# A change to a kernel

A Trainium2 kernel in Tile for eight cores. Each change is traced through the code before it is run; then its result is given, and at the end why.

## The inputs

From the reference program:

~~~python
D_MODEL = 2048
BATCH = 1
SEQ = 256
DEPTH = 1
RMS_EPS = 1e-6
ATTN_HEADS = 16
ATTN_HEAD_DIM = 128
Q_LORA = 512
KV_LORA = 256
IDX_HEADS = 16
IDX_DIM = 64
INDEX_TOPK = 256
Q_BLOCK = 128
SSM_EXPAND = 2
SSM_INNER = SSM_EXPAND * D_MODEL
SSM_HEAD_DIM = 64
SSM_HEADS = SSM_INNER // SSM_HEAD_DIM
SSM_GROUPS = 8
SSM_HEADS_PER_GROUP = SSM_HEADS // SSM_GROUPS
SSM_STATE = 128
SSM_CONV = 4
SSM_CONV_DIM = SSM_INNER + 2 * SSM_GROUPS * SSM_STATE
SSM_CHUNK = 256
PEER_HEADS = 8
PEER_NKEYS = 128
PEER_EXPERTS = PEER_NKEYS * PEER_NKEYS
PEER_KEY_DIM = 128
PEER_TOPK = 16
PEER_BLOCK = 128
IN_WIDTHS = (Q_LORA, KV_LORA, IDX_DIM, IDX_HEADS, SSM_INNER, SSM_CONV_DIM, SSM_HEADS, D_MODEL, D_MODEL)
IN_WIDTH = sum(IN_WIDTHS)
IN_OFFSETS = tuple(int(o) for o in np.cumsum(IN_WIDTHS)[:-1])
kernel_name = "hybrid_dsa_mamba2_peer_block"
~~~

The reference program's inputs, by name, type and shape, before any split over the cores:

~~~text
x: bfloat16 [1, 256, 2048]
g_norm1: bfloat16 [1, 2048]
w_in: bfloat16 [1, 2048, 15248]
g_cq: bfloat16 [1, 512]
g_ckv: bfloat16 [1, 256]
w_uq: bfloat16 [1, 512, 2048]
w_ukv: bfloat16 [1, 256, 4096]
g_qn: bfloat16 [1, 128]
g_kn: bfloat16 [1, 128]
w_iq: bfloat16 [1, 512, 1024]
w_o_attn: bfloat16 [1, 2048, 2048]
conv_w: bfloat16 [1, 4, 6144]
conv_b: bfloat16 [1, 6144]
dt_bias: bfloat16 [1, 64]
a_log: bfloat16 [1, 64]
d_skip: bfloat16 [1, 64]
g_ssm: bfloat16 [1, 4096]
w_o_ssm: bfloat16 [1, 4096, 2048]
w_out: bfloat16 [1, 2048, 2048]
g_norm2: bfloat16 [1, 2048]
w_peer_q: bfloat16 [1, 2048, 2048]
peer_keys: bfloat16 [1, 8, 2, 128, 128]
peer_u: bfloat16 [1, 16384, 2048]
peer_v: bfloat16 [1, 16384, 2048]
~~~

## The kernel

This version passes the check below. Parts that the changes do not touch are left out, as marked.

~~~python
import ml_dtypes
import numpy as np
from concourse import bass, mybir
BF = mybir.dt.bfloat16
F32 = mybir.dt.float32
U32 = mybir.dt.uint32
ALU = mybir.AluOpType
ACT = mybir.ActivationFunctionType
AX = mybir.AxisListType
G8 = [list(range(8))]
EIGHT = ("core_a", "core_b", "hbm")
EPS = 1e-6
NEG = -1.0e30
SENT = -3.0e38
KB = 1024
def input_shard_spec():
    col = (None, None, EIGHT)
    row = (None, EIGHT)
    return {
        "w_uq": col, "w_ukv": col, "w_o_attn": col, "w_o_ssm": col, "w_out": col, "w_peer_q": col,
        "peer_keys": (None, EIGHT, None, None, None),
        "peer_u": (None, EIGHT, None), "peer_v": (None, EIGHT, None),
        "dt_bias": row, "a_log": row, "d_skip": row, "g_ssm": row, "g_norm2": row,
    }
def _tables():
# ... lines 26 to 29 left out
        for tt in range(2):
# ... lines 31 to 39 left out
    fold = np.tile(np.eye(32, dtype=np.float32), (4, 1))
    hm = np.repeat(np.eye(4, dtype=np.float32), 32, axis=0)
    iota = np.tile(np.arange(128, dtype=np.float32), (128, 1))
    const = np.concatenate([fold, hm, iota], axis=1)
    tri = np.where(np.arange(128)[:, None] > np.arange(128)[None, :], NEG, 0.0).astype(np.float32)
    fold8 = np.tile(np.eye(16, dtype=np.float32), (8, 1))
# ... lines 46 to 51 left out
def kernel(tc, ins, outs):
    nc = tc.nc
    V, S, P, T, SY = nc.vector, nc.scalar, nc.gpsimd, nc.tensor, nc.sync
# ... lines 55 to 59 left out
    with tc.manual_schedule(engines={mybir.EngineType.PE, mybir.EngineType.DVE, mybir.EngineType.Activation, mybir.EngineType.Pool}), tc.sbuf_pool(name="small", bufs=1) as sm, tc.sbuf_pool(name="arena", bufs=1) as ar, \
            tc.psum_pool(name="pa", bufs=3) as ppa, tc.psum_pool(name="pf", bufs=5) as ppf:
        def at(shape, dtype, off, name, bufs=1):
            return ar.tile(shape, dtype, name=name, offset=off, bufs=bufs)
        def pa(shape, dtype=F32):
            return ppa.tile(shape, dtype, name="pa", tag="pa")
        def pf(shape, dtype=F32):
            return ppf.tile(shape, dtype, name="pf", tag="pf")
        def allgather(pairs, pattern="R p f -> S p R f", stream=None):
            with tc.collective(replica_groups=G8, shared_outs=[d for d, _ in pairs], sems=1, stream=stream) as cc:
                n = 0
                for d, s in pairs:
                    n += cc.remote_dma_broadcast_einops(d, s, remote_sem=cc.sems[0], repeat=pattern)
                cc.wait_inc(cc.sems[0], n, acquire=[d for d, _ in pairs])
                return cc.last_trigger
        class Region:
            def __init__(self, lo, hi):
                self.cur, self.hi = lo, hi
            def __call__(self, shape, dtype, name, bufs=1):
                n = int(np.prod(shape[1:])) * (4 if dtype in (F32, U32) else 2)
                o = self.cur
                self.cur = o + (n + 31) // 32 * 32 * bufs
                assert self.cur <= self.hi, (name, self.cur, self.hi)
                return at(shape, dtype, o, name, bufs)
        SYNC = mybir.DependencyInfo(mybir.DependencyClass.Sync, mybir.DependencyReason.DATA)
        ORDER = mybir.DependencyInfo(mybir.DependencyClass.NoSync, mybir.DependencyReason.DATA)
        chain = []
        def ld(out, in_, depth=3, behind=None):
            i = SY.dma_start(out=out, in_=in_).ins
            if behind is not None:
                tc.add_manual_dep(i, behind.ins.name, SYNC, reason="behind a send")
            if chain:
                tc.add_manual_dep(i, chain[-1].name, ORDER, reason="load order")
            if len(chain) >= depth:
                tc.add_manual_dep(i, chain[-depth].name, SYNC, reason="load depth")
            chain.append(i)
            return i
        RA = Region(0, 64 * KB)
        RM = Region(152 * KB, 184 * KB)
        WG0 = RA.cur
        RA.cur += 18 * KB
        WG = Region(WG0, WG0 + 18 * KB)
# ... lines 102 to 106 left out
        constb = sm.tile([128, constb_np.shape[1]], BF, name="constb")
        S.dma_start(out=constb[:, 0:256], in_=constb_d[:, 0:256])
# ... lines 109 to 115 left out
        for tt in range(2):
            ld(xt[tt][:], x_d[0, tt * 128:(tt + 1) * 128, :])
        vecs = sm.tile([52, 128], BF, name="vecs")
        S.dma_start(out=vecs[0:16, :], in_=ins["g_norm1"][0, :].rearrange("(k p) -> k p", p=128))
# ... lines 120 to 122 left out
        onesb = sm.tile([128, 1], BF, name="onesb")
        V.memset(onesb[:], 1.0)
        warm = sm.tile([128, 1], BF, name="warm")
        S.activation(warm[:], onesb[:], ACT.Exp)
        mhalf = sm.tile([128, 8], F32, name="mhalf")
        V.memset(mhalf[:], -0.5)
        def wslice(off, per, n):
            return w_in[0, :, bass.ds(pid * per + off, n)].rearrange("(k p) c -> p k c", p=128)
        const = sm.tile([128, const_np.shape[1]], F32, name="const")
# ... lines 132 to 134 left out
        ident = sm.tile([128, 128], F32, name="ident")
        V.tensor_copy(ident[:], identb)
        ident = ident[:]
        ones = sm.tile([128, 128], F32, name="ones")
# ... lines 139 to 149 left out
        g2b = sm.tile([128, 2], BF, name="g2b")
        P.dma_start(out=vecs[46:50, :], in_=ins["g_cq"][0, :].rearrange("(c p) -> c p", p=128))
        P.dma_start(out=vecs[50:52, :], in_=ins["g_ckv"][0, :].rearrange("(c p) -> c p", p=128))
        e1_block = tc.collective(replica_groups=G8, shared_outs=[call[tt][:].rearrange("p (r c) -> p r c", r=8) for tt in range(2)], sems=1)
        e1 = e1_block.__enter__()
        wdt = sm.tile([128, 16, 8], BF, name="wdt")
        hv = sm.tile([8, 2], BF, name="hv")
# ... lines 157 to 176 left out
        percore = sm.tile([128, per_core_np.shape[2]], F32, name="percore")
        pcd = per_core_d[bass.ds(pid, 1), :, :].rearrange("a p f -> (a p) f")
        ld(wdt[:], wslice(11088, 8, 8), depth=4)
        def ldwiq(q, behind=None):
            ld(wiq[:, 2 * q:2 * q + 2, :], ins["w_iq"][0, 256 * q:256 * q + 256, :].rearrange("(k p) c -> p k c", p=128), depth=4, behind=behind)
# ... lines 182 to 190 left out
        ssq = sm.tile([128, 2], F32, name="ssq")
        xb = [[pf([128, 8, 128], BF) for _ in range(2)] for _ in range(2)]
        for tt in range(2):
            for k in range(16):
                T.transpose(xb[tt][k // 8][:, k % 8, :], xt[tt][:, k * 128:(k + 1) * 128], identb)
            if tt == 0:
                T.transpose(gps[:], vecs[0:16, :], identb[0:16, 0:16])
                g1T = sm.tile([128, 16], F32, name="g1T")
# ... lines 199 to 202 left out
        def gmul(k):
            g = g1T[:, k].unsqueeze(2).to_broadcast([128, 8, 106])
            V.tensor_tensor(wgh[:, k], wc[:, k], g, ALU.mult)
            P.tensor_tensor(wgf[:, k], wc[:, k], g, ALU.mult)
        def hts(lo, hi):
            for k in range(lo, hi):
                V.tensor_scalar(hT[:, k, :], xT[:, k, :], g1T[:, k:k + 1], None, ALU.mult)
# ... lines 210 to 218 left out
        vps = pf([128, 52], BF)
        for i, (w, k0) in enumerate(((wgh, 0), (wgh, 8), (wgl, 0), (wgl, 8))):
            for tt in range(2):
                for k in range(k0, k0 + 8):
                    T.matmul(lat[tt][:], lhsT=xT[:, k, tt * 128:(tt + 1) * 128], rhs=w[:, k, :], start=(i == 0 and k == 0), stop=(i == 3 and k == 15))
        ms = sm.tile([128, 2], F32, name="ms")
        V.tensor_scalar(ms[:], ssq[:], 1.0 / 2048, EPS, ALU.mult, ALU.add)
        rst = sm.tile([128, 2], F32, name="rst")
        P.tensor_tensor(rst[:], ms[:], mhalf[:, 0:2], ALU.pow)
        vT = sm.tile([128, 52], F32, name="vT")
        def ccol(i, j):
            return 36 + j if i == 4 else 41 + j if i == 5 else (16 + 4 * j + i if j < 4 else 32 + i)
        def cdiags(*ii, eng=None):
            for i in ii:
                for j in range(4):
                    if eng is None:
                        S.activation(cdiag[:, i, j, :], identb, ACT.Copy, scale=vT[:, ccol(i, j):ccol(i, j) + 1])
                    else:
                        eng.tensor_scalar(cdiag[:, i, j, :], identb, vT[:, ccol(i, j):ccol(i, j) + 1], None, ALU.mult)
        hts(0, 4)
        def htsa(lo, hi):
            for k in range(lo, hi):
                S.activation(hT[:, k, :], xT[:, k, :], ACT.Copy, scale=g1T[:, k:k + 1])
        htsa(11, 13)
        def bcast_diag(col2, eng=None):
            diag = sm.tile([128, 2, 128], F32, name="diag")
            for tt in range(2):
                if eng is None:
                    V.tensor_scalar(diag[:, tt, :], ident, col2[:, tt:tt + 1], None, ALU.mult)
                else:
                    eng.activation(diag[:, tt, :], ident, ACT.Copy, scale=col2[:, tt:tt + 1])
            return diag
        def bcast_mm(diag):
            b = pa([128, 256])
            for tt in range(2):
                T.matmul(b[:, tt * 128:(tt + 1) * 128], lhsT=ones, rhs=diag[:, tt, :], start=True, stop=True)
            return b
        for tt in range(2):
            gate_e1 = V.tensor_scalar(cm[tt][:], lat[tt][:], rst[:, tt:tt + 1], None, ALU.mult)
        call8 = [call[tt][:].rearrange("p (r c) -> p r c", r=8) for tt in range(2)]
        e1.wait_inc(e1.sems[0], sum(e1.remote_dma_broadcast_einops(call8[tt], cm[tt][:], remote_sem=e1.sems[0], repeat="R p f -> S p R f") for tt in range(2)), acquire=call8)
        e1_block.__exit__(None, None, None)
        dg = bcast_diag(rst, S)
# ... lines 262 to 301 left out
        def uload(j, behind=None):
            un[j] = at([128, 4, 512], BF, int(nat[j] * KB), f"un{j}")
            for g in range(4):
                ld(un[j][32 * g:32 * g + 32], ins["peer_u"][0, j * 128:(j + 1) * 128, 512 * g:512 * g + 512].rearrange("(m k) d -> k m d", k=32),
                   depth=8, behind=behind)
        def utrans(*jj):
            for j in jj:
                uT[j] = at([128, 8, 128, 2], BF, int((nat[j - 1] if j else 28) * KB), f"uT{j}")
                src = un[j][:].rearrange("p m d -> p (m d)").bitcast(U32).rearrange("p (m h b i) -> p m b h i", m=4, h=2, b=8)
                dst = uT[j][:].rearrange("p b e z -> p (b e z)").bitcast(U32).rearrange("p (b m k) -> p m b k", b=8, m=4)
                for m in range(4):
                    V.transpose(dst[:, m], src[:, m])
# ... lines 314 to 316 left out
        for q in range(2):
            ld(woa[:, 8 * q:8 * q + 8, :], ins["w_o_attn"][0, 1024 * q:1024 * q + 1024, :].rearrange("(k p) c -> p k c", p=128), depth=8 if q == 0 else 5)
        def proj(i, lo=0, hi=16, b=None):
            if b is None:
                b = pf([128, 256])
            for k in range(lo, hi):
                lw = wbc[i - 4][:, k, :] if i >= 4 else wxs[i // 2][:, k, (i % 2) * 128:(i % 2 + 1) * 128]
                T.matmul(b[:], lhsT=lw, rhs=hT[:, k, :], start=(k == 0), stop=(k == 15))
            return b
        def cin(i, b):
            V.tensor_tensor(cins[i][:, 3:259], b[:], rstb[:], ALU.mult)
        def conv(i):
            c = pf([128, 256])
            for j in range(4):
                T.matmul(c[:], lhsT=cdiag[:, i, j, :], rhs=cins[i][:, j:j + 256], start=(j == 0), stop=(j == 3))
            return c
        def silu(i, c):
            cc = ccol(i, 4)
            S.activation(bct[:, i - 4, :] if i >= 4 else xsT[:, i, :], c[:], ACT.Silu, bias=vT[:, cc:cc + 1])
        def table(func):
            S.activation(warm[:], onesb[:], func)
        def cqscale(cc, hi=True, lo=True):
            d, g, b = (cqT, gqc, cqp[cc // 2][:, cc % 2, :]) if cc < 4 else (ckT, gkc, ckp[:, cc - 4, :])
            c = cc % 4
            if hi:
                S.activation(d[0][:, c, :], b, ACT.Copy, scale=g[:, c:c + 1])
            if lo:
                V.scalar_tensor_tensor(d[1][:, c, :], b, g[:, c:c + 1], d[0][:, c, :], ALU.mult, ALU.subtract)
        def ctrans(c0):
            b = (pf if c0 < 512 else pa)([128, 2, 256])
            for c in range(2):
                for tt in range(2):
                    T.transpose(b[:, c, tt * 128:(tt + 1) * 128], call[tt][:, c0 + c * 128:c0 + (c + 1) * 128], ident)
            return b
        p0 = proj(0)
        rbp = bcast_mm(dg)
        rstb = sm.tile([128, 256], F32, name="rstb")
# ... lines 354 to 356 left out
        dtk = sm.tile([128, 2, 8], F32, name="dtk")
        for tt in range(2):
            for k in range(16):
                T.matmul(dtp[:, tt, :], lhsT=hT[:, k, tt * 128:(tt + 1) * 128], rhs=wdt[:, k, :], start=(k == 0), stop=(k == 15))
        for tt in range(2):
            V.tensor_scalar(dtk[:, tt, :], dtp[:, tt, :], rst[:, tt:tt + 1], None, ALU.mult)
        cdiags(0, eng=V)
        ssc = sm.tile([128, 2, 2], F32, name="ssc")
        cj = RA([128, 512], BF, "cj")
        rsc = sm.tile([128, 2], F32, name="rsc")
        epsr = sm.tile([128, 2, 4], F32, name="epsr")
        WG = Region(WG0, WG0 + 18 * KB)
# ... lines 369 to 375 left out
        for tt in range(2):
# ... lines 377 to 385 left out
        for tt in range(2):
            T.transpose(kxp[:, tt * 128:(tt + 1) * 128], kx2[tt][:].rearrange("p a c -> p (a c)"), ident)
        dtt = pf([8, 256])
        for tt in range(2):
            T.transpose(dtt[:, tt * 128:(tt + 1) * 128], dtk[:, tt, :], ident)
        wb = pa([128, 16])
        for tt in range(2):
            T.matmul(wb[:], lhsT=selx[:, tt, :], rhs=call[tt][:, 832:848], start=(tt == 0), stop=(tt == 1))
        hvf = sm.tile([8, 4], F32, name="hvf")
# ... lines 395 to 400 left out
        wm = sm.tile([128, 2, 2, 4], F32, name="wm")
        w4 = sm.tile([128, 4], F32, name="w4")
        for z in range(2):
            V.tensor_tensor(wm[:, z], wb[:].rearrange("p (g a z) -> p z g a", g=2, a=4)[:, z], hm.unsqueeze(1).to_broadcast([128, 2, 4]), ALU.mult)
        V.tensor_reduce(w4[:], wm[:].rearrange("p z g a -> p (z g) a"), AX.X, ALU.add)
        qb = pa([128, 8, 32])
        for h in range(8):
# ... lines 408 to 418 left out
        S.activation(dcm[:, 2, :], dcm[:, 2, :], ACT.Exp, scale=-1.0)
        P.tensor_scalar(dcm[:, 3, :], dcm[:, 1, :], hvf[:, 0:1], 0.0, ALU.add, ALU.max)
        nat[6], nat[7] = wuqo, RA.cur / KB
        rls = [RA([128, 256], F32, f"rl{i}") for i in range(2)] + [at([128, 256], F32, (128 + i) * KB, f"rl{2 + i}") for i in range(2)]
        def ilogits(i):
            z, g = i // 2, i % 2
            b = pa([128, 256])
            for n, (a, kk) in enumerate(((0, 0), (1, 0), (0, 1))):
                T.matmul(b[:], lhsT=qiT[a][64 * z:64 * z + 64, 4 * g:4 * g + 4, :].rearrange("p h q -> p (h q)"), rhs=kxT[kk][64 * z:64 * z + 64, :], start=(n == 0), stop=(n == 2))
            V.tensor_scalar(rls[i][:], b[:], 0.0, w4[:, i:i + 1], ALU.max, ALU.mult)
# ... lines 429 to 437 left out
        c1 = conv(1)
        P.tensor_tensor(rls[0][:], rls[0][:], rls[1][:], ALU.add)
        V.tensor_tensor(rls[2][:], rls[2][:], rls[3][:], ALU.add)
        V.tensor_tensor(rls[0][:], rls[0][:], rls[2][:], ALU.add)
        S.activation(dcm[:, 2, :], dcm[:, 2, :], ACT.Ln, bias=1.0)
        table(ACT.Silu)
# ... lines 444 to 451 left out
        m8 = sm.tile([32, 8], F32, name="m8")
        V.scalar_tensor_tensor(work[:], nonc, NEG, scp[:], ALU.mult, ALU.add)
        proj(2, 8, 16, p2)
        P.tensor_tensor(dcm[:, 0, :], dcm[:, 2, :], dcm[:, 3, :], ALU.add)
        P.tensor_scalar(dcm[:, 2, :], dcm[:, 0, :], hvf[:, 2:3], -1.0, ALU.mult, ALU.mult)
        def topk():
            for _ in range(8):
                V.max(m8[:], work[:])
                yield
                V.match_replace(work[:], m8[:], work[:], SENT)
                yield
        tk = topk()
        def step(n=1):
            for _ in range(n):
                next(tk, None)
# ... lines 467 to 472 left out
        step(1)
        V.tensor_tensor_scan(dcm[:, 1, :], dcm[:, 4, :], dcm[:, 2, :], 0.0, ALU.mult, ALU.add)
        V.tensor_copy(dch[0:8, :], dcm[:, 1, :])
        P.tensor_tensor(dcm[:, 2, :], dcm[:, 1, :], dch[0:8, :], ALU.subtract)
# ... lines 477 to 495 left out
        for tt in range(2):
            for w in range(2):
                T.transpose(dps[:, tt, w, :], dcm[:, w, tt * 128:(tt + 1) * 128], ident[0:8, 0:8])
        dct = sm.tile([128, 2, 2, 8], F32, name="dct")
# ... lines 500 to 503 left out
        for tt in range(2):
# ... lines 505 to 508 left out
        for tt in range(2):
# ... lines 510 to 515 left out
        mall = sm.tile([128, 2, 256], BF, name="mall")
        allgather([(mall[:, tt, :], m01[16 * tt:16 * tt + 16, :]) for tt in range(2)], "R p f -> S (R p) f")
        V.tensor_scalar(rsc[:], ssc[:, 1], EPS, None, ALU.add)
        P.tensor_tensor(rsc[:], rsc[:], mhalf[:, 0:2], ALU.pow)
        for w in range(2):
            V.tensor_scalar(epsr[:, :, 2 * w:2 * w + 2], ssc[:, w].unsqueeze(2).to_broadcast([128, 2, 2]), EPS, EPS * EPS, ALU.mult, ALU.add)
        c0b = sm.tile([128, 8], F32, name="c0b")
        dif = at([128, 2, 8, 128], F32, 128 * KB, "dif")
# ... lines 524 to 537 left out
        cbp = pf([128, 3, 128])
        for i, (s, t) in enumerate(((0, 0), (1, 1), (0, 1))):
            T.matmul(cbp[:, i, :], lhsT=bct[:, 0, s * 128:(s + 1) * 128], rhs=bct[:, 1, t * 128:(t + 1) * 128], start=True, stop=True)
        cbs = RM([128, 3, 128], BF, "cbs")
        S.copy(cbs[:], cbp[:])
        ex = sm.tile([128, 2, 8], F32, name="ex")
# ... lines 544 to 546 left out
        gq = sm.tile([128, 128], F32, name="gq")
        V.tensor_scalar(gq[:], rv["g_qn"], 128.0 ** -0.5, None, ALU.mult)
        V.tensor_tensor(ex[:, 0, :], ex[:, 0, :], dct[:, 0, 0, :], ALU.mult)
        ss8 = sm.tile([128, 2, 4], F32, name="ss8")
# ... lines 551 to 553 left out
        rs8 = sm.tile([128, 2, 4], F32, name="rs8")
# ... lines 555 to 569 left out
        def qkss(tt, qp, kp):
            for j in range(2):
                S.activation(cj[:, 0:128], qp[:, j, :], ACT.Square, accum_out=ss8[:, tt, j:j + 1], scale=128.0 ** -0.5)
            for j in range(2):
                S.activation(cj[:, 0:128], kp[:, j, 0, :], ACT.Square, accum_out=ss8[:, tt, 2 + j:3 + j], scale=128.0 ** -0.5)
            S.activation(vv[:, tt], kp[:, :, 1, :], ACT.Copy, scale=rsc[:, tt:tt + 1])
            V.tensor_tensor(rs8[:, tt, :], ss8[:, tt, :], epsr[:, tt, :], ALU.add)
            P.tensor_tensor(rs8[:, tt, :], rs8[:, tt, :], mhalf[:, 0:4], ALU.pow)
        def qknorm(tt, qp, kp):
            for j in range(2):
                V.scalar_tensor_tensor(qkn[tt][:, j, :], qp[:, j, :], rs8[:, tt, j:j + 1], gq[:], ALU.mult, ALU.mult)
            for j in range(2):
                V.scalar_tensor_tensor(qkn[tt][:, 2 + j, :], kp[:, j, 0, :], rs8[:, tt, 2 + j:3 + j], rv["g_kn"], ALU.mult, ALU.mult)
# ... lines 583 to 593 left out
        def zproj(tt, lo=0, hi=16, zp=None):
            if zp is None:
                zp = pf([128, 512])
            for k in range(lo, hi):
                T.matmul(zp[:], lhsT=hT[:, k, tt * 128:(tt + 1) * 128], rhs=wz[k // 8][:, k % 8, :], start=(k == 0), stop=(k == 15))
            return zp
        def zgate(tt, zp):
            S.activation(z2[tt][:], zp[:], ACT.Silu, scale=rst[:, tt:tt + 1])
        thg = at([128, 4, 256], F32, 60 * KB, "thg")
        def gate(i, lo=0, hi=16, b=None):
            if b is None:
                b = pf([128, 256])
            for k in range(lo, hi):
                T.matmul(b[:], lhsT=wg[i // 2][:, k, (i % 2) * 128:(i % 2 + 1) * 128], rhs=hT[:, k, :], start=(k == 0), stop=(k == 15))
            return b
        def gtanh(i, b):
            V.tensor_tensor(thg[:, i, :], b[:], rstb[:], ALU.mult)
            S.activation(thg[:, i, :], thg[:, i, :], ACT.Tanh, scale=0.5)
        qkT = [RA([128, 4, 256], BF, f"qkT{i}") for i in range(2)]
        assert RA.cur <= 60 * KB, RA.cur / KB
        def qkt(w):
            b = pa([128, 2, 256])
            for j in range(2):
                for tt in range(2):
                    T.transpose(b[:, j, tt * 128:(tt + 1) * 128], qkn[tt][:, 2 * w + j, :], ident)
            S.copy(qkT[0][:, 2 * w:2 * w + 2, :], b[:])
            V.tensor_tensor(qkT[1][:, 2 * w:2 * w + 2, :], b[:], qkT[0][:, 2 * w:2 * w + 2, :], ALU.subtract)
        ssy = sm.tile([128, 2], F32, name="ssy")
        RZ = Region(128 * KB, 136 * KB)
        y2 = [RZ([128, 512], F32, f"y2_{tt}") for tt in range(2)]
        yj = RZ([128, 512], F32, "yj")
        msy = sm.tile([128, 2], F32, name="msy")
        rsy = sm.tile([128, 2], F32, name="rsy")
        RY = Region(cdiag0, cdiag0 + 6 * KB)
        ysT = [RY([128, 4, 128], BF, f"ysT{tt}") for tt in range(2)]
        yns = [RY([128, 512], BF, f"yn{tt}") for tt in range(2)]
        def yout(tt):
            yp = pf([128, 512])
            for h in range(8):
                T.matmul(yp[:, h * 64:(h + 1) * 64], lhsT=wd[tt][:, h, :], rhs=xdt[tt][:, h, :], start=(h == 0), stop=False)
            T.matmul(yp[:], lhsT=identb, rhs=xd[tt][:].rearrange("p h e -> p (h e)"), start=False, stop=True)
            return yp
        def ysq(tt):
            S.activation(yj[:], y2[tt][:], ACT.Square, accum_out=ssy[:, tt:tt + 1])
        def ypow(tt):
            V.tensor_scalar(msy[:, tt:tt + 1], ssy[:, tt:tt + 1], 1.0 / 512, EPS, ALU.mult, ALU.add)
            P.tensor_tensor(rsy[:, tt:tt + 1], msy[:, tt:tt + 1], mhalf[:, 0:1], ALU.pow)
        def ynorm(tt):
            V.scalar_tensor_tensor(yns[tt][:], y2[tt][:], rsy[:, tt:tt + 1], rv["g_ssm"], ALU.mult, ALU.mult)
        def ytrans(tt):
            b = pf([128, 4, 128], BF)
            for c in range(4):
                T.transpose(b[:, c, :], yns[tt][:, c * 128:(c + 1) * 128], identb)
            return S.copy(ysT[tt][:], b[:])
        atT = sm.tile([128, 2, 256], BF, name="atT")
        lg = [at([128, 2, 256], F32, qkn0 + tt * 2 * KB, f"lg{tt}") for tt in range(2)]
        pb = [at([128, 2, 256], BF, WG0 + (10 + tt) * KB, f"pb{tt}") for tt in range(2)]
        mx = [sm.tile([128, 3, 2], F32, name=f"mx{tt}") for tt in range(2)]
        def attout(tt):
            pT = at([128, 2, 2, 128], BF, WG0 + (8 + tt) * KB, f"pT{tt}")
            tb = pa([128, 2, 2, 128], BF)
            for j in range(2):
                for st in range(tt + 1):
                    T.transpose(tb[:, j, st, :], pb[tt][:, j, st * 128:(st + 1) * 128], identb)
            S.copy(pT[:, :, 0:tt + 1, :], tb[:, :, 0:tt + 1, :])
            return pT
        def attout2(tt, pT):
            ob = pa([128, 2, 128])
            for j in range(2):
                for st in range(tt + 1):
                    T.matmul(ob[:, j, :], lhsT=vv[:, st, j, :], rhs=pT[:, j, st, :], start=(st == 0), stop=(st == tt))
            return S.copy(atT[:, :, tt * 128:(tt + 1) * 128], ob[:])
        zp0 = zproj(0)
        qkss(1, *qk1)
        utrans(0)
        xtok = [RM([128, 8, 64], BF, f"xtok{st}") for st in range(2)]
        xdt = [at([128, 8, 64], BF, (140 + st) * KB, f"xdt{st}") for st in range(3)]
# ... lines 671 to 681 left out
        keys = sm.tile([128, 2, 128], BF, name="keys")
# ... lines 683 to 686 left out
        sall = at([128, 8, 2, 4, 128], BF, 12 * KB, "sall")
        with tc.collective(replica_groups=G8, shared_outs=[aall[:], sall[:, :, 0], sall[:, :, 1]], sems=3, stream="m") as cc:
            def e3a():
                n = cc.remote_dma_broadcast_einops(aall[:], atT[:].rearrange("p j t -> p (j t)"), remote_sem=cc.sems[2], repeat="R p f -> S p R f")
                cc.wait_inc(cc.sems[2], n, acquire=[aall[:]])
            def e3(tt):
                n = cc.remote_dma_broadcast_einops(sall[:, :, tt].rearrange("p r c t -> p r (c t)"), ysT[tt][:].rearrange("p c t -> p (c t)"),
                                                   remote_sem=cc.sems[tt], repeat="R p f -> S p R f")
                cc.wait_inc(cc.sems[tt], n, acquire=[sall[:, :, tt]])
            table(ACT.Silu)
            zgate(0, zp0)
# ... lines 698 to 704 left out
            for tt in range(2):
                sl = 128 * (tt + 1)
                b = pa([128, 2, 256])
                for j in range(2):
                    for n, (a, kk) in enumerate(((0, 0), (1, 0), (0, 1))):
                        T.matmul(b[:, j, 0:sl], lhsT=qkT[a][:, j, tt * 128:(tt + 1) * 128], rhs=qkT[kk][:, 2 + j, 0:sl], start=(n == 0), stop=(n == 2))
                lgb.append(b)
            for tt in range(2):
                sl = 128 * (tt + 1)
                V.scalar_tensor_tensor(lg[tt][:, :, 0:sl], mall[:, tt:tt + 1, 0:sl].to_broadcast([128, 2, sl]), NEG, lgb[tt][:, :, 0:sl], ALU.mult, ALU.add)
                V.tensor_reduce(mx[tt][:, 0, :], lg[tt][:, :, 0:sl], AX.X, ALU.max, negate=True)
                for j in range(2):
                    S.activation(lg[tt][:, j, 0:sl], lg[tt][:, j, 0:sl], ACT.Exp, bias=mx[tt][:, 0, j:j + 1], accum_out=mx[tt][:, 1, j:j + 1])
            def probs(tt):
                sl = 128 * (tt + 1)
                V.reciprocal(mx[tt][:, 2, :], mx[tt][:, 1, :])
                for j in range(2):
                    V.tensor_scalar(pb[tt][:, j, 0:sl], lg[tt][:, j, 0:sl], mx[tt][:, 2, j:j + 1], None, ALU.mult)
# ... lines 723 to 735 left out
            ypow(0)
            V.tensor_tensor(yof, yof, yp1[:], ALU.add)
            ynorm(0)
            V.tensor_tensor(y2[1][:], z2[1][:], yof, ALU.mult)
# ... lines 740 to 754 left out
        gtanh(2, g2_)
        utrans(1)
        g3 = gate(3)
        gtanh(3, g3)
        utrans(2)
        xTown = sm.tile([128, 2, 2, 128], BF, name="xTown")
        xps = pf([128, 2, 2, 128], BF)
        for tt in range(2):
# ... lines 763 to 767 left out
        for q in range(2):
            ld(wout[:, 8 * q:8 * q + 8, :], ins["w_out"][0, 1024 * q:1024 * q + 1024, :].rearrange("(k p) c -> p k c", p=128), depth=8, behind=gate_e3 if q == 0 else None)
        wpq = at([128, 16, 256], BF, 168 * KB, "wpq")
        wpqv = ins["w_peer_q"][0].rearrange("(r b i z) c -> r i b (z c)", r=8, b=8, i=16)
        uload(5)
        uload(6)
        def ldwpq(r, behind=None):
            ld(wpq[16 * r:16 * r + 16].rearrange("p (b z) c -> p b (z c)", z=2), wpqv[r], depth=8, behind=behind)
        for r in range(4):
            ldwpq(r)
        RX = Region(8 * KB, 12 * KB)
        RS = Region(84 * KB, 86 * KB)
# ... lines 780 to 782 left out
        def oattn(tt):
            b = pf([128, 2, 128])
            for mc in range(2):
                for k in range(16):
                    T.matmul(b[:, mc, :], lhsT=woa[:, k, mc * 128:(mc + 1) * 128], rhs=aall[:, k // 2, (k % 2) * 256 + 128 * tt:(k % 2) * 256 + 128 * tt + 128], start=(k == 0), stop=(k == 15))
            tg = thg[:, 0:2, halves[tt]]
            V.scalar_tensor_tensor(tg, tg, 1.0, b[:], ALU.add, ALU.mult)
        def ossm(tt):
            last = []
            for mc in range(2):
                b = pf([128, 128])
                for k in range(32):
                    T.matmul(b[:], lhsT=wos[:, k, mc * 128:(mc + 1) * 128], rhs=sall[:, k // 4, tt, k % 4, :], start=(k == 0), stop=(k == 31))
                tg = thg[:, 2 + mc, halves[tt]]
                V.scalar_tensor_tensor(tg, tg, 1.0, b[:], ALU.add, ALU.mult)
                last.append(V.tensor_tensor(mix[tt][:, mc], thg[:, mc, halves[tt]], tg, ALU.add))
            return last[1]
        mix = [RX([128, 2, 128], BF, f"mix{tt}") for tt in range(2)]
        x1T = [sm.tile([128, 2, 128], F32, name=f"x1T{tt}") for tt in range(2)]
# ... lines 802 to 805 left out
        g2 = sm.tile([128, 2], F32, name="g2")
        V.tensor_copy(g2[:], g2b[:])
        iob = sm.tile([128, 128, 2], BF, name="iob")
        V.tensor_copy(iob[:], iota.unsqueeze(2).to_broadcast([128, 128, 2]))
        def wo(tt):
            for z in range(2):
                b = pf([128, 128])
                for n in range(16):
                    k = 2 * (n % 8) + n // 8
                    T.matmul(b[:], lhsT=wout[:, k, :].rearrange("p (c z) -> p z c", z=2)[:, z, :], rhs=mxall[tt][:, k // 2, k % 2, :], start=(n == 0), stop=(n == 15))
                V.scalar_tensor_tensor(x1T[tt][:, z], b[:], 0.5, xTown[:, tt, z], ALU.mult, ALU.add)
                last = V.tensor_scalar(x1g[tt][:, z], x1T[tt][:, z], g2[:, z:z + 1], None, ALU.mult)
            S.activation(sq[tt][:], x1T[tt][:], ACT.Square)
            return last
        def wosum(tt):
            rb = pa([1, 128])
            for z in range(2):
                T.matmul(rb[:], lhsT=onesb[:], rhs=sq[tt][:, z, :], start=(z == 0), stop=(z == 1))
            S.copy(srow[tt][:], rb[:])
        with tc.collective(replica_groups=G8, shared_outs=[t[:, :, m] for t in mxall for m in range(2)], sems=4, stream="x") as cc:
            def e4(tt):
                n = [cc.remote_dma_broadcast_einops(mxall[tt][:, :, m], mix[tt][:, m], remote_sem=cc.sems[2 * tt + m], repeat="R p f -> S p R f") for m in range(2)]
                for m in range(2):
                    cc.wait_inc(cc.sems[2 * tt + m], n[m], acquire=[mxall[tt][:, :, m]])
            oattn(0)
            utrans(3, 4)
            gate_e4 = ossm(0)
            e4(0)
            oattn(1)
            utrans(5)
            gate_e4 = ossm(1)
            for r in range(4, 8):
                ldwpq(r, behind=gate_e4)
            utrans(6)
            e4(1)
        RQ = Region(20 * KB, 28 * KB)
        qTt = [RQ([128, 2, 256], BF, f"qTt{i}") for i in range(2)]
        ms2 = sm.tile([128, 2], F32, name="ms2")
        rst2 = sm.tile([128, 2], F32, name="rst2")
        scs = [RQ([128, 2, 128], F32, f"sc{tt}") for tt in range(2)]
        def qproj(tt):
            b = pa([128, 2, 128])
            for c in range(2):
                for k in range(16):
                    kk = 2 * (k % 8) + k // 8
                    T.matmul(b[:, c, :], lhsT=wpq[:, kk, c * 128:(c + 1) * 128], rhs=xall[:, tt, k % 8, k // 8, :], start=(k == 0), stop=(k == 15))
            for c in range(2):
                S.copy(qTt[0][:, c, halves[tt]], b[:, c, :])
                V.tensor_tensor(qTt[1][:, c, halves[tt]], b[:, c, :], qTt[0][:, c, halves[tt]], ALU.subtract)
        def rms2(tt):
            rp = pa([128, 1])
            T.matmul(rp[:], lhsT=s8[tt][:], rhs=ones[0:8, 0:1], start=True, stop=True)
            V.tensor_scalar(ms2[:, tt:tt + 1], rp[:], 1.0 / 2048, EPS, ALU.mult, ALU.add)
            P.tensor_tensor(rst2[:, tt:tt + 1], ms2[:, tt:tt + 1], mhalf[:, 0:1], ALU.pow)
        def scores(tt):
            b = pa([128, 2, 128])
            for c in range(2):
                for i in range(2):
                    T.matmul(b[:, c, :], lhsT=qTt[i][:, c, halves[tt]], rhs=keysT[:, c, :], start=(i == 0), stop=(i == 1))
            S.activation(scs[tt][:], b[:], ACT.Copy, scale=rst2[:, tt:tt + 1])
        with tc.collective(replica_groups=G8, shared_outs=[xall[:, tt, :, z] for tt in range(2) for z in range(2)] + [t[:] for t in s8], sems=6, stream="y") as cc:
            def e5(tt):
                n = [cc.remote_dma_broadcast_einops(xall[:, tt, :, z], x1g[tt][:, z], remote_sem=cc.sems[2 * tt + z], repeat="R (b i) f -> S (R i) b f", sizes=dict(i=16)) for z in range(2)]
                for z in range(2):
                    cc.wait_inc(cc.sems[2 * tt + z], n[z], acquire=[xall[:, tt, :, z]])
            def s2(tt):
                n = cc.remote_dma_broadcast_einops(s8[tt][:], srow[tt][:], remote_sem=cc.sems[4 + tt], repeat="R p f -> S (R p) f")
                cc.wait_inc(cc.sems[4 + tt], n, acquire=[s8[tt][:]])
            gate_e5 = wo(0)
            e5(0)
            uload(7, behind=gate_e5)
            kb = pf([128, 2, 128], BF)
            for c in range(2):
                T.transpose(kb[:, c, :], keys[:, c, :], identb)
            keysT = sm.tile([128, 2, 128], BF, name="keysT")
            S.copy(keysT[:], kb[:])
            gate_e5 = wo(1)
            e5(1)
            wosum(0)
            s2(0)
            qproj(0)
            wosum(1)
            s2(1)
            for j in range(8, 16):
                uload(j, behind=gate_e5)
        vnat = [None] * 16
        vslot = [52, 56, 80, 64, 68, 72, 76, 0, 4, 60, 8, 32, 36, 40, 44, 48]
        def vload(j):
            vnat[j] = at([128, 2048], BF, vslot[j] * KB, f"vn{j}")
            ld(vnat[j][:], ins["peer_v"][0, j * 128:(j + 1) * 128, :], depth=8 if j < 2 else 3)
        acts = [at([128, 4, 256], BF, (12 + 2 * i) * KB, f"act{i}") for i in range(4)]
        uts = [RQ([128, 2, 256], F32, f"ut{i}") for i in range(2)]
        def unit(j, tt=None):
            if ub[j // 2] is None:
                ub[j // 2] = pf([128, 2, 256])
            b = ub[j // 2]
            o, r = (slice(0, 256), slice(0, 2)) if tt is None else (halves[tt], tt)
            for k in range(16):
                T.matmul(b[:, j % 2, o], lhsT=uT[j][:, k // 2, :, k % 2], rhs=xall[:, r, k // 2, k % 2, :], start=(k == 0), stop=(k == 15))
        ub = [None] * 8
        def unitact(jp):
            S.activation(acts[jp // 2][:, 2 * (jp % 2):2 * (jp % 2) + 2, :], uts[jp % 2][:], ACT.Gelu)
        def unitdone(jp):
            rb = rstb2[:].unsqueeze(1).to_broadcast([128, 2, 256])
            if jp < 6:
                S.copy(uts[jp % 2][:], ub[jp][:])
                P.tensor_tensor(uts[jp % 2][:], uts[jp % 2][:], rb, ALU.mult)
            else:
                V.tensor_tensor(uts[jp % 2][:], ub[jp][:], rb, ALU.mult)
            if 0 < jp < 7:
                unitact(jp - 1)
            if jp >= 6:
                unitact(jp)
        RR = Region(86 * KB, 88 * KB)
        cand = RR([128, 16, 16], F32, "cand")
        eq = RR([128, 16, 16], F32, "eq")
        res = [sm.tile([128, 3, 16], F32, name=f"res_{tt}") for tt in range(2)]
        def route(tt):
            sc = scs[tt]
            s16 = sm.tile([128, 2, 16], F32, name=f"s16_{tt}")
            i16 = sm.tile([128, 2, 16], U32, name=f"i16_{tt}")
            cc2 = range(2)
            for c in cc2:
                V.max(s16[:, c, 0:8], sc[:, c, :])
            yield
            for c in cc2:
                V.max_index(i16[:, c, 0:8], s16[:, c, 0:8], sc[:, c, :])
            yield
            for c in cc2:
                V.match_replace(sc[:, c, :], s16[:, c, 0:8], sc[:, c, :], SENT)
            yield
            for c in cc2:
                V.max(s16[:, c, 8:16], sc[:, c, :])
            yield
            V.tensor_tensor(cand[:], s16[:, 0, :].unsqueeze(2).to_broadcast([128, 16, 16]),
                            s16[:, 1:2, :].to_broadcast([128, 16, 16]), ALU.add)
            for c in cc2:
                V.max_index(i16[:, c, 8:16], s16[:, c, 8:16], sc[:, c, :])
            yield
            cf = cand[:].rearrange("p a b -> p (a b)")
            tp = sm.tile([128, 16], F32, name=f"tp_{tt}")
            pp = sm.tile([128, 16], U32, name=f"pp_{tt}")
            V.max(tp[:, 0:8], cf)
            i16f = sm.tile([128, 2, 16], F32, name=f"i16f_{tt}")
            V.tensor_copy(i16f[:], i16[:])
            yield
            V.max_index(pp[:, 0:8], tp[:, 0:8], cf)
            ng = sm.tile([128, 3], F32, name="ng", bufs=2)
            V.tensor_scalar(ng[:, 0:1], tp[:, 0:1], -1.0, None, ALU.mult)
            yield
            V.match_replace(cf, tp[:, 0:8], cf, SENT)
            yield
            V.max(tp[:, 8:16], cf)
            yield
            V.max_index(pp[:, 8:16], tp[:, 8:16], cf)
            S.activation(tp[:], tp[:], ACT.Exp, bias=ng[:, 0:1], accum_out=ng[:, 1:2])
            yield
            hl = sm.tile([128, 2, 16], U32, name=f"hl_{tt}")
            V.tensor_scalar(hl[:, 0, :], pp[:], 4, None, ALU.logical_shift_right)
            V.tensor_scalar(hl[:, 1, :], pp[:], 15, None, ALU.bitwise_and)
            hlf = sm.tile([128, 2, 16], F32, name=f"hlf_{tt}")
            V.tensor_copy(hlf[:], hl[:])
            yield
            eqs = (eq, cand)
            for c in cc2:
                V.tensor_tensor(eqs[c][:], hlf[:, c, :].unsqueeze(2).to_broadcast([128, 16, 16]),
                                iota[:, 0:16].unsqueeze(1).to_broadcast([128, 16, 16]), ALU.is_equal)
            yield
            for c in cc2:
                P.tensor_tensor(eqs[c][:], eqs[c][:], i16f[:, c:c + 1, :].to_broadcast([128, 16, 16]), ALU.mult)
            yield
            for c in cc2:
                V.tensor_reduce(res[tt][:, 1 + c, :], eqs[c][:], AX.X, ALU.add)
            V.reciprocal(ng[:, 2:3], ng[:, 1:2])
            V.tensor_scalar(res[tt][:, 0, :], tp[:], ng[:, 2:3], None, ALU.mult)
            yield
        def sendroute(tt):
            b = pa([16, 3, 128])
            for c in range(3):
                T.transpose(b[:, c, :], res[tt][:, c, :], ident)
            rtm = sm.tile([16, 3, 128], BF, name=f"rtm{tt}")
            S.copy(rtm[:], b[:])
            a2a_in("r", [(rts[tt][:], rtm[:], "R k c (S p) -> S (R k) c p")])
        def a2a_in(stream, moves):
            with tc.collective(replica_groups=G8, shared_outs=[d for d, _, _ in moves], sems=1, stream=stream) as cc:
                n = 0
                for d, src, pattern in moves:
                    n += cc.remote_dma_broadcast_einops(d, src, remote_sem=cc.sems[0], rearrange=pattern)
                cc.wait_inc(cc.sems[0], n, acquire=[d for d, _, _ in moves])
        rts = [sm.tile([128, 3, 16], BF, name=f"rt{tt}") for tt in range(2)]
        aoh = [at([128, 8, 128, 2], BF, (176 + 4 * tt) * KB, f"aoh{tt}") for tt in range(2)]
        gr, gs = [None, None], [None, None]
        bohs = [None, None]
        def onehots(tt):
            tv = [rts[tt][:, c, :].rearrange("p (t u) -> p t u", u=2).unsqueeze(2).to_broadcast([128, 8, 128, 2]) for c in range(3)]
            io = iob[:].unsqueeze(1).to_broadcast([128, 8, 128, 2])
            bohs[tt] = at([128, 8, 128, 2], BF, (160 + 4 * tt) * KB, f"boh{tt}")
            V.tensor_tensor(aoh[tt][:], tv[1], io, ALU.is_equal)
            V.tensor_tensor(aoh[tt][:], aoh[tt][:], tv[0], ALU.mult)
            V.tensor_tensor(bohs[tt][:], tv[2], io, ALU.is_equal)
        def gates(tt):
            g = at([128, 8, 16, 16], BF, (120 + 4 * tt) * KB, f"gsend{tt}")
            gr[tt] = at([128, 8, 16, 16], BF, (28, 168)[tt] * KB, f"gr{tt}")
            for q in range(4):
                b = pa([128, 4, 128])
                for t in range(4):
                    T.matmul(b[:, t, :], lhsT=bohs[tt][:, 2 * q + t // 2, :, t % 2], rhs=aoh[tt][:, 2 * q + t // 2, :, t % 2], start=True, stop=True)
                S.copy(g[:].rearrange("j s i p -> j (s i) p")[:, :, 4 * q:4 * q + 4], b[:].rearrange("j p e -> j e p"))
            a2a_in("r", [(gr[tt][:].rearrange("j r i p -> j r (i p)"), g[:].rearrange("j s i p -> j (s i p)"), "R j (S f) -> S j R f")])
        def finish_gates(tt, lo=0, hi=4):
            if lo == 0:
                gs[tt] = at([128, 16, 128], BF, (160 + 4 * tt) * KB, f"gs{tt}")
            for i in range(lo, hi):
                V.tensor_tensor(gs[tt][:, 4 * i:4 * i + 4, :].rearrange("j i (r p) -> j i r p", r=8), gr[tt][:, :, 4 * i:4 * i + 4, :].rearrange("j r i p -> j i r p"),
                                acts[i][:, :, tt * 128:(tt + 1) * 128].rearrange("j i (r p) -> j i r p", r=8), ALU.mult)
        def rsteps(g, n):
            for _ in range(n):
                next(g, None)
        r0, r1 = route(0), route(1)
        unit(0, 0)
        rms2(0)
        scores(0)
        rsteps(r0, 6)
        unit(1, 0)
        unit(2, 0)
        qproj(1)
        rms2(1)
        unit(0, 1)
        scores(1)
        dg = bcast_diag(rst2, S)
        rsteps(r0, 7)
        utrans(7)
        rsteps(r0, 20)
        utrans(8)
        for j in range(16):
            vload(j)
        unit(1, 1)
        unit(2, 1)
        unit(3)
        rbp = bcast_mm(dg)
        rstb2 = sm.tile([128, 256], F32, name="rstb2")
        S.copy(rstb2[:], rbp[:])
        sendroute(0)
        rsteps(r1, 13)
        unit(4)
        unitdone(0)
        utrans(9)
        rsteps(r1, 20)
        unit(5)
        unitdone(1)
        unit(6)
        utrans(10)
        onehots(0)
        sendroute(1)
        unit(7)
        unitdone(2)
        utrans(11)
        gates(0)
        unit(8)
        utrans(12)
        unitdone(3)
        unit(9)
        onehots(1)
        utrans(13)
        unit(10)
        unit(11)
        utrans(14)
        unitdone(4)
        gates(1)
        unit(12)
        utrans(15)
        unit(13)
        unitdone(5)
        unit(14)
        unitdone(6)
        unit(15)
        finish_gates(0, 0, 3)
        unitdone(7)
        finish_gates(0, 3, 4)
        x1p = pa([128, 2, 256])
        for c in range(2):
            for tt in range(2):
                T.transpose(x1p[:, tt, :].rearrange("p (c z) -> p z c", z=2)[:, c, :], x1T[tt][:, c, :], ident)
        x1k = at([128, 2, 256], F32, 172 * KB, "x1k")
        S.copy(x1k[:], x1p[:])
        x1o = [at([16, 8, 256], F32, (144 + 8 * tt) * KB, f"x1o{tt}") for tt in range(2)]
        with tc.collective(replica_groups=G8, shared_outs=[t[:] for t in x1o], sems=1, stream="r") as cc:
            n = 0
            for tt in range(2):
                n += cc.remote_dma_broadcast_einops(x1o[tt][:], x1k[:, tt, :], remote_sem=cc.sems[0], rearrange="R (S p) f -> S p R f")
            cc.wait_inc(cc.sems[0], n, acquire=[t[:] for t in x1o])
        out = outs[0]
        RF = Region(88 * KB, 120 * KB)
        parts = ((0, 0, 2048), (1, 0, 1024), (1, 1024, 512), (1, 1536, 256), (1, 1792, 256))
        ysn = [RF([128, n], BF, f"ysn{i}") for i, (_, _, n) in enumerate(parts)]
        yrv = [RF([128, n], BF, f"yrv{i}") for i, (_, _, n) in enumerate(parts)]
        fall = [RF([128, n], BF, f"fall{i}") for i, (_, _, n) in enumerate(parts)]
        fin = [RF([16, n], BF, f"fin{i}") for i, (_, _, n) in enumerate(parts)]
        def vchunk(i, q, mids=()):
            tt, d0, n = parts[i]
            w = min(n, 512)
            b = pf([128, w])
            mids = dict(mids)
            for j in range(16):
                if j in mids:
                    mids[j]()
                T.matmul(b[:], lhsT=gs[tt][:, j, :], rhs=vnat[j][:, d0 + q * w:d0 + q * w + w], start=(j == 0), stop=(j == 15))
            S.copy(ysn[i][:, q * w:q * w + w // 2], b[:, 0:w // 2])
            V.tensor_copy(ysn[i][:, q * w + w // 2:q * w + w], b[:, w // 2:w])
        def reduce(i, q):
            tt, d0, n = parts[i]
            w = min(n, 512)
            fb = pa([16, w])
            T.matmul(fb[:], lhsT=fold8, rhs=yrv[i][:, q * w:q * w + w], start=True, stop=True)
            V.tensor_tensor(fin[i][:, q * w:q * w + w], fb[:], x1o[tt][:].rearrange("p r f -> p (r f)")[:, d0 + q * w:d0 + q * w + w], ALU.add)
        def red(i, q):
            return lambda: reduce(i, q)
        with tc.collective(replica_groups=G8, shared_outs=[t[:] for t in yrv + fall], sems=10, stream="v") as cc:
            def a2a(i):
                n = cc.remote_dma_broadcast_einops(yrv[i][:], ysn[i][:], remote_sem=cc.sems[i], rearrange="R (S p) f -> S (R p) f")
                cc.wait_inc(cc.sems[i], n, acquire=[yrv[i][:]])
            def gat(i):
                n = cc.remote_dma_broadcast_einops(fall[i][:], fin[i][:], remote_sem=cc.sems[5 + i], repeat="R p f -> S (R p) f")
                cc.wait_inc(cc.sems[5 + i], n, acquire=[fall[i][:]])
            vchunk(0, 0)
            finish_gates(1)
            vchunk(0, 1)
            vchunk(0, 2)
            vchunk(0, 3)
            a2a(0)
            vchunk(1, 0)
            vchunk(1, 1, tuple((4 * q, red(0, q)) for q in range(4)))
            gat(0)
            a2a(1)
            vchunk(2, 0)
            a2a(2)
            vchunk(3, 0, ((0, red(1, 0)), (8, red(1, 1))))
            gat(1)
            a2a(3)
            vchunk(4, 0, ((4, red(2, 0)),))
            gat(2)
            a2a(4)
            for i in (3, 4):
                reduce(i, 0)
                gat(i)
        for i, (tt, d0, n) in enumerate(parts):
            SY.dma_start(out=out[0, tt * 128:(tt + 1) * 128, d0:d0 + n], in_=fall[i][:])
~~~

## The check

Each version is built for the chip and then run in the instruction-level simulator with its race detector on. The run must end, and the outputs must be finite and agree with the reference within bounds. A version can fail by a data race, a semaphore race, a deadlock, NaN or inf, wrong values, a read of memory that it has not written, or a refusal by the build. The simulator fills memory that was never written with NaN and refuses most reads of bytes that still belong to an earlier tile. Tile gives a tile its slot at its first write; tiles of one tag take their slots in the order in which the code first writes them, while other ready work may be reordered; a deadlock over slots is found when the kernel is built.

## Change 1, to the kernel above

~~~diff
--- before.py
+++ after.py
@@ -1045,9 +1045,9 @@
         rbp = bcast_mm(dg)
         rstb2 = sm.tile([128, 256], F32, name="rstb2")
         S.copy(rstb2[:], rbp[:])
-        sendroute(0)
         rsteps(r1, 13)
         unit(4)
+        sendroute(0)
         unitdone(0)
         utrans(9)
         rsteps(r1, 20)
@@ -1055,31 +1055,31 @@
         unitdone(1)
         unit(6)
         utrans(10)
-        onehots(0)
-        sendroute(1)
         unit(7)
         unitdone(2)
+        unit(8)
+        sendroute(1)
         utrans(11)
+        onehots(0)
+        unit(9)
+        unitdone(3)
+        utrans(12)
+        unit(10)
+        utrans(13)
+        onehots(1)
+        unit(11)
+        unitdone(4)
         gates(0)
-        unit(8)
-        utrans(12)
-        unitdone(3)
-        unit(9)
-        onehots(1)
-        utrans(13)
-        unit(10)
-        unit(11)
+        unit(12)
         utrans(14)
-        unitdone(4)
-        gates(1)
-        unit(12)
         utrans(15)
         unit(13)
         unitdone(5)
         unit(14)
         unitdone(6)
+        gates(1)
+        finish_gates(0, 0, 3)
         unit(15)
-        finish_gates(0, 0, 3)
         unitdone(7)
         finish_gates(0, 3, 4)
         x1p = pa([128, 2, 256])
@@ -1088,19 +1088,20 @@
                 T.transpose(x1p[:, tt, :].rearrange("p (c z) -> p z c", z=2)[:, c, :], x1T[tt][:, c, :], ident)
         x1k = at([128, 2, 256], F32, 172 * KB, "x1k")
         S.copy(x1k[:], x1p[:])
-        x1o = [at([16, 8, 256], F32, (144 + 8 * tt) * KB, f"x1o{tt}") for tt in range(2)]
-        with tc.collective(replica_groups=G8, shared_outs=[t[:] for t in x1o], sems=1, stream="r") as cc:
-            n = 0
-            for tt in range(2):
-                n += cc.remote_dma_broadcast_einops(x1o[tt][:], x1k[:, tt, :], remote_sem=cc.sems[0], rearrange="R (S p) f -> S p R f")
-            cc.wait_inc(cc.sems[0], n, acquire=[t[:] for t in x1o])
+        x1o = [at([128, 256], F32, 144 * KB, "x1o0"), at([16, 8, 256], F32, 152 * KB, "x1o1")]
+        a2a_in("r", [(x1o[0][:], x1k[:, 0, :], "R (S p) f -> S (p R) f"), (x1o[1][:], x1k[:, 1, :], "R (S p) f -> S p R f")])
+        x1q = [x1o[0], at([64, 256], F32, 145 * KB, "x1q1")]
+        for c in range(4):
+            SY.dma_start(out=x1q[1][16 * c:16 * c + 16], in_=x1o[1][:, c, :])
         out = outs[0]
         RF = Region(88 * KB, 120 * KB)
         parts = ((0, 0, 2048), (1, 0, 1024), (1, 1024, 512), (1, 1536, 256), (1, 1792, 256))
         ysn = [RF([128, n], BF, f"ysn{i}") for i, (_, _, n) in enumerate(parts)]
-        yrv = [RF([128, n], BF, f"yrv{i}") for i, (_, _, n) in enumerate(parts)]
-        fall = [RF([128, n], BF, f"fall{i}") for i, (_, _, n) in enumerate(parts)]
-        fin = [RF([16, n], BF, f"fin{i}") for i, (_, _, n) in enumerate(parts)]
+        rows2 = (128, 64)
+        yrv = [RF([r, 8, 256], BF, f"yrv{i}") for i, r in enumerate(rows2)] + [RF([128, n], BF, f"yrv{2 + i}") for i, (_, _, n) in enumerate(parts[2:])]
+        fall = [RF([r, 8, 256], BF, f"fall{i}") for i, r in enumerate(rows2)] + [RF([128, n], BF, f"fall{2 + i}") for i, (_, _, n) in enumerate(parts[2:])]
+        fin = [RF([r, 256], BF, f"fin{i}") for i, r in enumerate(rows2)] + [RF([16, n], BF, f"fin{2 + i}") for i, (_, _, n) in enumerate(parts[2:])]
+        fsum = [at([r, 256], F32, (146 + i) * KB, f"fsum{i}") for i, r in enumerate(rows2)]
         def vchunk(i, q, mids=()):
             tt, d0, n = parts[i]
             w = min(n, 512)
@@ -1117,29 +1118,33 @@
             w = min(n, 512)
             fb = pa([16, w])
             T.matmul(fb[:], lhsT=fold8, rhs=yrv[i][:, q * w:q * w + w], start=True, stop=True)
-            V.tensor_tensor(fin[i][:, q * w:q * w + w], fb[:], x1o[tt][:].rearrange("p r f -> p (r f)")[:, d0 + q * w:d0 + q * w + w], ALU.add)
+            V.tensor_tensor(fin[i][:, q * w:q * w + w], fb[:], x1o[1][:].rearrange("p r f -> p (r f)")[:, d0 + q * w:d0 + q * w + w], ALU.add)
         def red(i, q):
             return lambda: reduce(i, q)
+        def vsum(i):
+            V.tensor_reduce(fsum[i][:], yrv[i][:].rearrange("q r f -> q f r"), AX.X, ALU.add)
+            V.tensor_tensor(fin[i][:], fsum[i][:], x1q[i][:], ALU.add)
         with tc.collective(replica_groups=G8, shared_outs=[t[:] for t in yrv + fall], sems=10, stream="v") as cc:
             def a2a(i):
-                n = cc.remote_dma_broadcast_einops(yrv[i][:], ysn[i][:], remote_sem=cc.sems[i], rearrange="R (S p) f -> S (R p) f")
+                n = cc.remote_dma_broadcast_einops(yrv[i][:], ysn[i][:], remote_sem=cc.sems[i],
+                                                   **(dict(rearrange=f"R (S p) (c f) -> S {('(p c)', '(c p)')[i]} R f", sizes=dict(f=256)) if i < 2 else dict(rearrange="R (S p) f -> S (R p) f")))
                 cc.wait_inc(cc.sems[i], n, acquire=[yrv[i][:]])
             def gat(i):
-                n = cc.remote_dma_broadcast_einops(fall[i][:], fin[i][:], remote_sem=cc.sems[5 + i], repeat="R p f -> S (R p) f")
+                n = cc.remote_dma_broadcast_einops(fall[i][:], fin[i][:], remote_sem=cc.sems[5 + i], repeat="R p f -> S p R f" if i < 2 else "R p f -> S (R p) f")
                 cc.wait_inc(cc.sems[5 + i], n, acquire=[fall[i][:]])
-            vchunk(0, 0)
             finish_gates(1)
-            vchunk(0, 1)
-            vchunk(0, 2)
-            vchunk(0, 3)
+            for q in range(4):
+                vchunk(0, q)
             a2a(0)
             vchunk(1, 0)
-            vchunk(1, 1, tuple((4 * q, red(0, q)) for q in range(4)))
+            vsum(0)
+            vchunk(1, 1)
             gat(0)
             a2a(1)
             vchunk(2, 0)
             a2a(2)
-            vchunk(3, 0, ((0, red(1, 0)), (8, red(1, 1))))
+            vsum(1)
+            vchunk(3, 0)
             gat(1)
             a2a(3)
             vchunk(4, 0, ((4, red(2, 0)),))
@@ -1148,5 +1153,8 @@
             for i in (3, 4):
                 reduce(i, 0)
                 gat(i)
-        for i, (tt, d0, n) in enumerate(parts):
+        SY.dma_start(out=out[0, 0:128, :].rearrange("(r p) (c f) -> p c r f", p=16, f=256), in_=fall[0][:].rearrange("(p c) r f -> p c r f", p=16))
+        for c in range(4):
+            SY.dma_start(out=out[0, 128:256, 256 * c:256 * c + 256].rearrange("(r p) f -> p r f", p=16), in_=fall[1][16 * c:16 * c + 16])
+        for i, (tt, d0, n) in list(enumerate(parts))[2:]:
             SY.dma_start(out=out[0, tt * 128:(tt + 1) * 128, d0:d0 + n], in_=fall[i][:])
~~~

### Trace

1. Hunks in order.
   - `sendroute(0)` moves after `unit(4)`: pa bank, stream "r".
   - `sendroute(1)`, `onehots`, `gates` move later and `finish_gates(0, 0, 3)` moves ahead of `unit(15)`: `aoh`, `bohs`, `gsend`, `gr`, `acts`, `gs`, pa.
   - `x1o[0]` becomes [128,256] at 144 KB; `x1q[1]` [64,256] at 145 KB is filled by four SY DMAs.
   - `yrv`, `fall`, `fin` for parts 0 and 1 change shape; `fsum` is added at 146 and 147 KB.
   - `vsum` replaces the `fold8` matmuls for parts 0 and 1.
   - `a2a`/`gat` patterns change for i < 2; `finish_gates(1)` moves before `vchunk(0, 0)`.
   - Output DMAs for parts 0 and 1 are rewritten.

2. Route order. `sendroute(0)` reads `res[0]`, whose last writes are in the final step of r0; `rsteps(r0, 20)` runs out the generator well before. Does `rsteps(r1, 13)`, now ahead, disturb it? r1 reuses `cand`, but `res`, `tp`, `i16` carry the tt in their names and `ng` has two buffers. `sendroute(0)` touches only `res[0]`. `sendroute(1)` follows `rsteps(r1, 20)`. Both results are complete.

3. Consumers of the routes. `onehots(0)` reads `rts[0]` after `sendroute(0)`, and `onehots(1)` comes after `sendroute(1)`. `gates(0)` follows `onehots(0)`; `gates(1)` follows `onehots(1)`. Stream "r" still sees route 0, route 1, gates 0, gates 1, x1. The sends do not swap, so the per-block `cc.sems[0]` counts keep their order.

4. PSUM slots. pf has 5. `unit(0)` opens ub[0], `unit(2)` ub[1], `unit(4)` ub[2], and `unitdone(0)` reads ub[0]. A middle trip: `unit(8)` opens ub[4] after `unitdone(2)`, leaving ub[3] and ub[4]. Last: `unit(14)` opens ub[7] with ub[6] pending. At most three are live. pa tiles (sendroute, the four in each `gates`, `x1p`) are each copied out by S before a fourth is needed; the copies follow their matmuls in program order, so three slots rotate.

5. Is `finish_gates(0, 0, 3)` too early before `unit(15)`? It reads acts[0..2], which are jp 0 to 5. `unitdone(5)` calls `unitact(4)`, and `unitdone(6)` calls `unitact(5)` and `unitact(6)`. Both precede it. acts[3] needs jp 7 and is read by `finish_gates(0, 3, 4)` after `unitdone(7)`. `finish_gates(1)` is later still.

6. Overlaid addresses. gs[0] at 160 KB covers `bohs[0]`, last read by `gates(0)`; gs[1] at 164 covers `bohs[1]`, last read by `gates(1)`, and `finish_gates(1)` comes after. gr[0] at 28 KB covers uT[0], last read by `unit(0, 1)`. gr[1] at 168 covers wpq, last read by `qproj(1)`.
   The gsend tiles at 120 and 124 KB are the question: `gates(0)` now comes between `utrans(13)` and `unit(12)`, so uT[12] must not lie at 120; `gates(1)` comes between `utrans(15)` and `unit(15)`, so uT[15] must not lie at 124. The table `nat` is left out. From the old order, 120 cannot be nat[7..10], whose bytes were live then; nat[11], nat[12] and nat[14] stay unseen. No printed line shows a clash.

7. Cycles. PE meets `gates(1)` after `unit(14)`; it needs `bohs[1]` and `aoh[1]` from DVE, issued before `unitdone(6)`. DVE then meets `finish_gates(0, 0, 3)`, which waits for gr[0], sent by every core earlier in its own order. `unitdone(7)` on DVE waits for `unit(15)`, which waits for the gates(1) matmuls, all behind nothing later. No engine waits on its own later instruction.

8. Receiving x. `x1k[:, 0, :]` on core R holds columns 256R to 256R+255 for 128 tokens. "R (S p) f -> S (p R) f" puts token 16S+p, column block R, on partition 8p+R of x1o[0]: 16·8 = 128 partitions. For tt = 1, x1o[1] is [16,8,256] with block R in the middle dim, and `x1q[1][16 * c:16 * c + 16]` takes block c: partition 16c+p. All 64 rows are written before `vsum(1)`. Blocks 4 to 7 stay in x1o[1] for `reduce`, whose parts start at column 1024.

9. Space at 144 KB and up: x1o[0] 1 KB, x1q[1] 145–146, fsum 146–147 and 147–148, x1o[1] 152–160. Nothing overlaps. Region RF: ysn 8192; yrv 4096+4096+1024+512+512 = 10240; fall 10240; fin 512+512+1024+512+512 = 3072. The sum is 31744 of 32768 bytes, so the assertion holds.

10. Exchange. For i = 0, ysn[0] is [128,2048] with c = 8: "S (p c) R f" gives partition 8p+c, source R, 256 columns, matching yrv[0] [128,8,256]. For i = 1, n = 1024 gives c = 4 and partition 16c+p, matching [64,8,256]. Does splitting one source partition over several destination partitions break the helper? The passing `e5` uses "R (b i) f -> S (R i) b f", where several source partitions land in one destination row, so partition regrouping is within its use. The dict adds `sizes=dict(f=256)`; S and R come from the group.

11. `vsum`. `tensor_reduce` on "q f r" folds the eight sources R into F32 `fsum`, along the free dim, which the Trainium skill's VectorE page allows. Then `fsum[i]` plus `x1q[i]`: partition 8p+c for i = 0, 16c+p for i = 1, both agreeing with step 8. Both SBUF inputs start at partition 0, so the two-quadrant hazard does not arise. The F32 accumulation avoids a bf16 accumulator. Acquire on yrv[i] precedes the read: `a2a(0)` before `vsum(0)`, `a2a(1)` before `vsum(1)`.

12. Remaining reductions. `red(2, 0)` and `reduce(3/4, 0)` use two-dimensional yrv and fin [16,n] as before. Every `gat(i)` follows the code writing fin[i]. Semaphores 0–4 and 5–9 are each used once.

13. Output of part 1. fall[1] partition 16c+p, middle R = the core owning tokens 16R+p. `out[0, 128:256, 256 * c:...]` as "(r p) f -> p r f" is [16,8,256]; tokens and columns agree for c = 0..3.

14. Output of part 0. `fall[0][:].rearrange("(p c) r f -> p c r f", p=16)` has c stepping one whole partition in a non-leading dim. The Trainium skill's DMA page warns that such an SBUF pattern mis-addresses on silicon, because only dim 0 selects partitions. Does the pattern survive? SBUF steps for p and c are 8 rows and 1 row, counts 16 and 8: they fuse into 128 rows of step 1. The DRAM side has p step 2048 and c step 256, and 8·256 = 2048, so it also fuses into 128 steps of 256. Both sides therefore reduce to 128 × 8 × 256 with one partition dim. Part 1 has only four of eight column blocks, cannot fuse on the DRAM side, and uses separate DMAs. Whether the builder performs the fusion is not printed; a flat reading gives the same values either way.

15. Weighing. Shapes, partition maps, acts order and RF space hold. Remaining risks are the split-partition output view of fall[0], possibly refused or mis-addressed, and the unseen `nat` table under the later gates. The riskiest new access is the fall[0] store, closed by the `out[0, 0:128, :].rearrange("(r p) (c f) -> p c r f", ...)` line, whose p and c strides fuse. The forecast is a pass.

Verdict before the run: it passes the check (chance of passing: 73 in 100).

### Result

The version read memory that it had not written, or went out of bounds.

~~~text
concourse.bass_interp.WorkerFailure: Worker process crashed during simulation: 1 (exit code 1), 2 (exit code 1), 3 (exit code 1), 4 (exit code 1), 5 (exit code 1), 6 (exit code 1), 7 (exit code 1), 8 (exit code 1)
Worker 1 raised ValueError: fall0_2421: access pattern [[16384, 16], [256, 64], [1, 256]] at element offset 0, with 2-byte elements, spans bytes [0, 32768) of each partition, counted from the tensor's first byte there, but the tensor's bytes there are [0, 4096). On trn2 a run past the end does not wrap into the next partition: it lands on whatever is allocated after the tensor in the same one. Keep the access inside the tensor, or allocate one tensor that covers the whole range
(The other workers' errors are in this exception's `raised`, and on stderr.)
~~~

## Trying a fix

The message concerns `fall[0]`, a [128, 8, 256] tile with 2,048 bf16 elements, 4096 bytes, per partition. Its view "(p c) r f -> p c r f" has steps 16384, 2048, 256 and 1 with counts 16, 8, 8 and 256. As 8 · 256 = 2048, c and r join into [256, 64], the pattern printed; p stays at 16. Step 14 expected p and c to fuse instead. Only the leading dim selects partitions, so 64 · 256 elements of 2 bytes reach byte 32768. The store's `in_` set this off. A repair can keep all 128 partitions in the leading dim of the SBUF side and regroup in DRAM, where p steps 2048 and c 256 with count 8, hence one dim of 128. The part 1 stores take partition slices and lack the slip.

~~~diff
--- before.py
+++ after.py
@@ -1154,5 +1154,5 @@
                 reduce(i, 0)
                 gat(i)
-        SY.dma_start(out=out[0, 0:128, :].rearrange("(r p) (c f) -> p c r f", p=16, f=256), in_=fall[0][:].rearrange("(p c) r f -> p c r f", p=16))
+        SY.dma_start(out=out[0, 0:128, :].rearrange("(r p) (c f) -> (p c) r f", p=16, f=256), in_=fall[0][:])
         for c in range(4):
             SY.dma_start(out=out[0, 128:256, 256 * c:256 * c + 256].rearrange("(r p) f -> p r f", p=16), in_=fall[1][16 * c:16 * c + 16])
~~~

The SBUF side becomes the plain tile, 128 partitions of 4096 bytes, and the DRAM side [[256, 128], [32768, 8], [1, 256]], so both shapes are [128, 8, 256] and each value keeps its place. The view must merge p and c from two source groups; the `wpqv` view already merges z with c that way. The remaining risk is a fault hidden until now, chiefly in the regrouped sends to `yrv` and `x1o[0]` or in the overlays. A pass is more likely than not. Chance of passing: 77 in 100.

The patched version passed the check.

The run confirms that both DRAM dims merge, and the check finds no further fault; the patched version was not run on a chip. Keeping all 128 partitions in the leading dim is one repair and not the only one: separate stores over slices of partitions, as part 1 has them, would also keep the access inside the rows. The patch cures the fault: the values that the change meant to store go to the addresses it meant, in one DMA whose SBUF side now stays inside its rows. It gives up no part of the change.

## Why change 1 failed

The rule stands in the Trainium skill's page on DMA and in the message: an SBUF-side pattern takes its partition from dim 0 only, and a later dim that steps whole partitions runs on inside the row. Before the change the store passed `fall[i][:]`, with all 128 partitions in dim 0. By that page, which measured it on trn2, a chip would read unrelated SBUF bytes for every c above 0.

The trace in hindsight. Step 14 stood at the right line and cited the right warning, then dismissed it: "they fuse into 128 rows of step 1". The arithmetic that p and c could merge is sound, but nothing printed before the run said that the builder merges dim 0 with the next. The closing remark, "a flat reading gives the same values either way", assumes just the reading that the cited page says the chip does not use. What would have shown it is the strides set out in the written order p, c, r, f: c steps one whole row and is not dim 0.

Step 15 named the store as a risk, then let the same unproved fusion close it. The RF space of step 9, 31744 of 32768 bytes, holds on a recount. The unseen addresses questioned in step 6 stand unchanged in the patched version, which passed.

To carry over. When a change splits the partition axis of an SBUF tile by `rearrange` in a DMA operand, write out the step and count of each dim after the first; if one with a count above 1 steps a row or any whole number of rows, treat it as an out-of-row access, even if the dims could be merged on paper.
